# A change to a kernel

A Trainium2 kernel in raw Bass. Each change is traced through the code before it is run; then its result is given, and at the end why.

## The inputs

From the reference program:

~~~python
D_MODEL = 1024
BATCH = 1
SEQ = 512
DEPTH = 2
N_MIXERS = 2
EPS = 1e-6
ATTN_HEADS = 16
ATTN_KV_HEADS = 4
ATTN_HEAD_DIM = D_MODEL // ATTN_HEADS
ATTN_GROUP = ATTN_HEADS // ATTN_KV_HEADS
WINDOW = 128
BLOCK = 128
ROPE_THETA = 500000.0
ROPE_DIM = ATTN_HEAD_DIM // 4
Q_W = ATTN_HEADS * ATTN_HEAD_DIM
KV_W = ATTN_KV_HEADS * ATTN_HEAD_DIM
MEM_LEN = 256
MEM_HEADS = 4
MEM_HEAD_DIM = 128
MEM_W = MEM_HEADS * MEM_HEAD_DIM
LRU_WIDTH = D_MODEL
LRU_BLOCKS = 8
LRU_BLOCK_DIM = LRU_WIDTH // LRU_BLOCKS
LRU_C = 8.0
CONV_WIDTH = 4
CONV_LEFT = (CONV_WIDTH - 1) // 2
ATTN_IN_W = Q_W + 2 * KV_W + MEM_W
LRU_IN_W = 2 * LRU_WIDTH + MEM_W
MIX_OUT_W = Q_W + MEM_W
D_FF = 4 * D_MODEL
NEG = -1e30
GRID_W = 64
WIN_H_MAX = 8
WIN_W = 16
COL_BLOCK = 16
COL_SLAB = 32
NA_HEADS = 8
NA_HEAD_DIM = 64
NA_WIDTH = NA_HEADS * NA_HEAD_DIM
GLA_HEADS = 4
GLA_DK = 64
GLA_DV = 128
GLA_QK_WIDTH = GLA_HEADS * GLA_DK
GLA_V_WIDTH = GLA_HEADS * GLA_DV
GLA_GATE_RANK = 16
GLA_TAU = 16.0
def setup_inputs(seed=0):
    out = dict(first_inputs(seed))
    for name, value in second_inputs(seed + 1).items():
        if name != "x":
            out[name + "_2"] = value
    return out
def setup_inputs(seed=0):
    import zlib
    import numpy as np
    out = dict(_drawn_inputs(seed))
    spreads = {}
    factors = {'mem_norm': 7.019,
     'attn_sinks': 8.0,
     'lru_ba': 36.867,
     'lru_bx': 8.0,
     'ffn1_norm_2': 4.528,
     'na_rpb_2': 3.245,
     'na_gain_2': 16.299,
     'gla_gain_2': 27.004,
     'ffn2_norm_2': 6.389,
     'b_gate_f_2': 2.939,
     'b_gate_b_2': 2.746}
    for name, (base, spread) in spreads.items():
        noise = np.random.default_rng([zlib.crc32(name.encode()), seed]).standard_normal(out[name].shape)
        drawn = base * np.exp(spread * noise) if base else spread * noise
        out[name] = __import__('jax').numpy.asarray(drawn.astype(out[name].dtype))
    for name, factor in factors.items():
        out[name] = (out[name] * factor).astype(out[name].dtype)
    return out
~~~

## The kernel

This version passes the check below. Parts that the changes do not touch are left out, as marked.

~~~python
import itertools
import math
import numpy as np
import concourse.bass as bass
from concourse import mybir
F32 = mybir.dt.float32
F32R = mybir.dt.float32r
I32 = mybir.dt.int32
U8 = mybir.dt.uint8
ALU = mybir.AluOpType
ACT = mybir.ActivationFunctionType
AX_X = mybir.AxisListType.X
P = 128
D = 1024
DT = D // P
S = 512
SB = S // P
MEM = 256
DEPTH = 2
# ... lines 20 to 22 left out
WIN_HEADS, WIN_KV, WIN_GROUP, WIN_D = 16, 4, 4, 64
MEM_HEADS, MEM_D = 4, 128
CONV = 4
ROWS, COLS = 8, 64
CB = 16
SLAB_C = 32
NCB = COLS // CB
# ... lines 30 to 33 left out
SLAB_T = 16
BANK = 512
# ... lines 36 to 43 left out
NA_OFF = [int(np.clip(j * CB - 8, 0, COLS - SLAB_C)) - j * CB for j in range(NCB)]
# ... lines 45 to 49 left out
    def __init__(self, name, kind, slabs, tiles, blocks, layer=None, group=None, norm=None, next_norm=None, src=None,
                 alpha=None, last=False, tile0=0):
        self.name, self.kind, self.slabs, self.tiles, self.blocks = name, kind, slabs, tiles, blocks
        self.ktiles = tiles // blocks
        self.layer, self.group, self.src, self.alpha, self.tile0 = layer, group, src, alpha, tile0
        self.norm = norm
        self.next_norm = next_norm
        self.last = last
# ... lines 58 to 89 left out
    at = dict(slab=0, hid=0, swi=0)
    for p in ph:
        p.at = dict(at)
# ... lines 93 to 100 left out
for _p, _next in zip(PHASES, PHASES[1:] + [None]):
# ... lines 102 to 106 left out
BY_NAME = {_p.name: _p for _p in PHASES}
MEM_SLAB = BY_NAME["memk0"].at["slab"]
MEM_SLABS = 8
IN_TILES = (10, 8, 0, 2, 4, 6, 12, 14)
GATED_TILES = (12, 13, 14, 15, 8, 9, 10, 11, 16, 17, 18, 19, 0, 1, 4, 5, 20, 21, 22, 23, 2, 3, 6, 7)
# ... lines 112 to 121 stand in the diff
KEYS = 1
SUB = 64
CODES = 32
GLINK = 2
SPREAD = (4, 5, 2, 3)
# ... lines 127 to 136 left out
def program(nc, a, out):
    def sem(name):
        return nc.alloc_semaphore(name)
    base = 16512
    KB = 1024
# ... lines 142 to 148 left out
    w_hi = at("w_hi", [2, SLAB_T * P], F32R, o_spl)
    w_lo = at("w_lo", [2, SLAB_T * P], F32R, o_spl + 16 * KB)
    eps_ones = at("eps_ones", [P], F32, o_mem)
    mk = [at(f"mk{l}", [MEM_HEADS, MEM], F32, o_mem + 8 * l * KB) for l in range(DEPTH)]
    mv = [at(f"mv{l}", [MEM // P, MEM_HEADS * MEM_D], F32, o_mem + (8 * l + 4) * KB) for l in range(DEPTH)]
# ... lines 154 to 157 left out
    mem_hi = at("mem_hi", [DT, MEM], F32R, o_big + 48 * KB)
    mem_lo = at("mem_lo", [DT, MEM], F32R, o_big + 72 * KB)
# ... lines 160 to 201 left out
    nk = at("nk", [4, S], F32, o_big + 56 * KB)
# ... lines 203 to 221 left out
    ident = const("ident", [P])
# ... lines 223 to 231 left out
    tmp = const("tmp", [2, S])
# ... lines 233 to 240 left out
    rec = const("rec", [4])
# ... lines 242 to 257 left out
    ps = nc.alloc_psum_tensor("ps", [P, 8, BANK], F32)
# ... lines 259 to 267 left out
    lo_done = sem("lo_done")
    mm_done = sem("mm_done")
    evac = sem("evac")
    mv_mm = sem("mv_mm")
# ... lines 272 to 292 left out
    r_ready = sem("r_ready")
    silu_done = sem("silu_done")
    hval = sem("hval")
    hid_h = sem("hid_h")
    hid_ready = sem("hid_ready")
    s_ready = sem("s_ready")
    s_read = sem("s_read")
    mx_done = sem("mx_done")
    nm_ready = sem("nm_ready")
    sm_ready = sem("sm_ready")
    exp_done = sem("exp_done")
    esink_done = sem("esink_done")
    pt_psum = sem("pt_psum")
# ... lines 306 to 313 stand in the diff
    ot_ready = sem("ot_ready")
    rope_step = sem("rope_step")
    rope_sc = sem("rope_sc")
# ... lines 317 to 319 left out
    rope_done = sem("rope_done")
# ... lines 321 to 401 left out
    Q = 4
    EV0 = 2 * Q
    def wait_all_dense(eng, slab):
        eng.wait_ge(evac, EV0 + Q * slab)
    class Unit:
        pass
    def window_units():
        us = []
        for pair, half, b in itertools.product(range(2), range(2), range(SB)):
            u = Unit()
            kbs = [k for k in (b - 1, b, b + 1) if 0 <= k < SB]
            u.nk, u.d, u.kind, u.wide, u.nh, u.s_bank = len(kbs), WIN_D, "window", True, 4, 0
            k0 = kbs[0] * P
            heads = [(g, 2 * half + i) for g in range(2) for i in range(2)]
            u.q = [proj[g * WIN_D:(g + 1) * WIN_D, pair * 4 + i, b * P:(b + 1) * P] for g, i in heads]
            u.k = [proj[g * WIN_D:(g + 1) * WIN_D, 8 + pair, k0:k0 + u.nk * P] for g, i in heads]
            u.mask = win_mask[:, (kbs[0] - b + 1) * P:(kbs[0] - b + 1 + u.nk) * P]\
                .unsqueeze(1).to_broadcast([P, 2, u.nk * P])
# ... lines 420 to 426 stand in the diff
            u.lo = mixA_lo[:, t0:t0 + 2, b * P:(b + 1) * P]
            us.append(u)
        return us
    def memory_units(l):
        us = []
        q0, nh = ((12, 4), (16, 2))[l]
        hi, lo, t0 = ((mixA_hi, mixA_lo, 8), (mixM_hi, mixM_lo, 0))[l]
        for b, h0 in itertools.product(range(SB), range(0, MEM_HEADS, nh)):
            u = Unit()
            u.nk, u.d, u.kind, u.layer, u.nh = MEM // P, MEM_D, "memory", l, nh
            u.q = [proj[:, q0 + h0 + i, b * P:(b + 1) * P] for i in range(nh)]
            u.k = [mk[l][:, h0 + i, :] for i in range(nh)]
# ... lines 439 to 448 left out
        us = []
# ... lines 450 to 473 left out
    SECTIONS = {"window": window_units() + memory_units(0), "mem1": memory_units(1),
                "near0": near_units(0), "near1": near_units(1)}
    un = fin = 0
    for name, us in SECTIONS.items():
# ... lines 478 to 482 left out
    def score_sb(u):
        if u.n < 2:
            return sc_first[u.n][:]
        rows = sc_n if u.kind == "near" else sc_m if u.kind == "memory" and u.layer else sc
        return rows[:, u.n % 2, :, 0:u.nk * P]
    def turned(u):
        if u.kind == "memory" and u.layer:
            return pt_m[:, u.n % 2].rearrange("p b h k -> p b (h k)")
        return (pt_n if u.kind == "near" else pt)[:, u.n % 2, 0:u.nk, :]
    def turned_ps(u):
        if u.nh == 2:
# ... lines 494 to 499 stand in the diff
        return ps[:, u.s_bank:u.s_bank + u.nh // 2, :].rearrange("p b (h k) -> p (b h) k", h=2)
    def score_pieces(u, i):
# ... lines 502 to 514 stand in the diff
        return o_all[:, u.j, :] if u.kind == "near" else tmp[:, u.f % 2, :]
    def out_sb(u):
        o = out_row(u)
        return o[:, u.half * 256:u.half * 256 + 256] if u.kind == "near" else o[:, 0:u.ntile * P]
    NVT = {}
    NVT["window"], NVT["gla0"], NVT["near0"], NVT["gla1"], NVT["near1"] = 0, 2, 2 + 2, 2 + 6, 2 + 8
    OUT2_AT = [BY_NAME[f"out2_{l}"].at["slab"] for l in range(DEPTH)]
    GATED_AT = [BY_NAME[f"in2_{l}"].at["slab"] for l in range(DEPTH)]
    def gated_tile(t):
        n = GATED_TILES[t]
        if n >= 20:
            return (nq, nk)[n % 4 // 2][:, 2 + n % 2, :]
# ... lines 527 to 541 left out
    def _(sp):
# ... lines 543 to 549 left out
        sp.dma_start(ident[:], a["ident"]).then_inc(const_in, 16)
        sp.dma_start(na_mask[:], a["na_mask"]).then_inc(const_in, 16)
        for p in PHASES:
            w = p.tiles * P
            if p.name == "in1_1":
                sp.wait_ge(o_psum, SECTIONS["window"][-1].n + 1)
                sp.dma_start(wg_lru[:], a["gates"][:, 0:4].rearrange("p n w -> p n w")).then_inc(wg_in[0], 16)
                for j in range(p.slabs):
                    s = MIX_IN + j
                    sp.wait_ge(lo_done, s - 1)
# ... lines 560 to 564 left out
            with sp.Fori(1 if p.name == "in1_0" else 0, p.slabs // 2) as i:
                for q in range(2):
                    sp.wait_ge(lo_done, 2 * i + (p.at["slab"] + q - 1))
# ... lines 568 to 574 left out
    def _(pool):
        pool.memset(neg_half[:], -0.5).then_inc(half_set, 1)
        def rope_halves(n):
# ... lines 578 to 581 left out
            pool.wait_ge(evac, EV0 + Q * (n + 2))
            t0 = ROPE_TILES[2 * n]
            for lane in (0, WIN_D):
                for to, src in ((lane, lane + 8), (lane + 8, lane)):
# ... lines 586 to 591 stand in the diff
            return (DT - 1) * (n - 1) - 4 * (n > gained(MIX_NEXT))
        def squares(n, wait, own=DT):
            pool.wait_ge(ss_mm, n)
# ... lines 595 to 647 left out
        def exponents(l):
            pool.wait_ge(gs_done, l + 1)
            for s, H in enumerate(STEPS):
# ... lines 651 to 654 left out
                for part in range(2):
                    to = dec[:, decay_slot(s), part].rearrange("p f s -> p (f s)").rearrange("p (n u h) -> p n u h", u=2, h=H)
# ... lines 657 to 665 left out
        def near(l):
# ... lines 667 to 669 left out
            def bias(u):
                off = NA_OFF[u.j] + 16
# ... lines 672 to 683 left out
            pool.wait_ge(evac, EV0 + Q * (GATED_AT[l] + 4))
# ... lines 685 to 690 left out
                                            [:, :, c0:c0 + SLAB_C])
                last.then_inc(vg_ready, 1)
            for u in us[2:]:
# ... lines 694 to 699 stand in the diff
                squares(n, lambda m: pool.wait_ge(evac, 3 * m + half_out(0, 0)), 4)
                for b in range(4):
                    pool.wait_ge(half_sq, b + 1)
                    pool.wait_ge(ssq_ready, 4 + b + DT * n)
                    pool.tensor_tensor(ssq[:], ssq[:], tmp[:, b % 2, :], ALU.add).then_inc(ssq_ready, 1)
# ... lines 705 to 709 left out
            if p.kind == "resid" and p.last:
                e = Q // p.blocks
                n, wait = gained(p.next_norm), lambda m: pool.wait_ge(evac, e * m + (EV0 + Q * p.at["slab"] + e))
                if p.name in ("out2_0", "out2_1"):
                    wait = lambda m: pool.wait_ge(evac, m + (EV0 + Q * (p.at["slab"] + 2) + 1))
# ... lines 715 to 718 left out
    TERMS = ((0, 0), (0, 1), (1, 0))
    @blk.tensor
    def _(pe):
# ... lines 722 to 734 left out
        def memory_sums():
            pe.wait_ge(mem_sq_done, 1)
            pe.matmul(ps[:, 6, 0:MEM], ones[:], mem_sq[:, 0, :], start=True, stop=True).then_inc(mem_ss, 1)
# ... lines 738 to 751 left out
        def product(p, src, ready=None, base_ready=0, rms=None):
            s0 = p.at["slab"]
            def slab(i, q, between=None):
                pe.wait_ge(lo_done, 2 * i + (s0 + q + 1))
                if not (isinstance(i, int) and s0 + 2 * i + q < 2):
                    pe.wait_ge(evac, 2 * Q * i + (EV0 + Q * (s0 + q - 1)))
                order = [(b, k) for b in range(p.blocks) for k in range(p.ktiles)]
                for b, k in order:
# ... lines 760 to 763 left out
                    to = ps[:, 2 * q + b, :]
# ... lines 765 to 767 left out
                    if k == p.ktiles - 1:
                        last.then_inc(mm_done, Q // p.blocks)
# ... lines 770 to 788 left out
        def first_out(q, k0, k1):
            s = MEM_SLAB + MEM_SLABS + q
            if k0 == 0:
# ... lines 792 to 798 stand in the diff
                                     (mixA_hi, mixA_lo)[xp][:, k, :], start=(k == 0 and m == 0),
                                     stop=(k == 11 and m == 2))
            if k1 == 12:
                last.then_inc(mm_done, Q)
        def gated_out(l, m):
# ... lines 804 to 806 left out
            if b == 0:
                pe.wait_ge(lo_done, s + 1)
            if m < 2:
                pe.wait_ge(evac, EV0 + Q * OUT2_AT[l])
            else:
                pe.wait_ge(evac, EV0 + Q * OUT2_AT[l] + m - 1)
# ... lines 813 to 817 left out
            last.then_inc(mm_done, 1)
        def near_out(p):
            l, s0 = p.layer - 2, p.at["slab"] + 2
            by_row = dict(j=NCB, r=ROWS)
            pe.wait_ge(ot_ready, SECTIONS[f"near{l}"][-1].f + 1)
            for m in range(DT):
                q, b = m // 4, m % 4
                if b == 0:
                    pe.wait_ge(lo_done, s0 + q + 1)
                if m == 6:
                    pe.wait_ge(evac, EV0 + Q * s0)
                to = ps[:, m, :].rearrange("p (r j c) -> p r j c", j=NCB, c=CB)
                for k in range(4):
                    t = (b * 4 + k) * P
                    parts = (mixN_hi[:, k, :].rearrange("p (j r c) -> p r j c", **by_row),
                             mixN_lo[:, :, k, :].rearrange("p j (r c) -> p r j c", r=ROWS))
                    for n, (wp, xp) in enumerate(TERMS):
# ... lines 835 to 867 stand in the diff
                pe.wait_ge(s_read, u.n)
            if u.kind == "memory" and u.layer == 0:
                pe.wait_ge(evac, EV0 + Q * (MEM_SLAB + 4))
            if u.n == 8:
                pe.wait_ge(rope_done, 10)
            for i, (bank, col, off, n) in score_order(u):
                o, keys = ps[:, bank, col:col + n], u.k[i]
                if u.kind == "near":
                    o = o.rearrange("p (r c) -> p r c", c=SLAB_C)
                else:
                    keys = keys[:, off:off + n]
# ... lines 879 to 887 stand in the diff
                for i in range(u.nh):
                    last = pe.transpose(turned_ps(u)[:, kb, i * P:(i + 1) * P],
                                        score_sb(u)[:, i, kb * P:(kb + 1) * P], ident[:])
            last.then_inc(pt_psum, 1)
        def weigh(u):
            pe.wait_ge(pt_ready, u.n + 1)
            if u.n:
                pe.wait_ge(o_ready, u.n)
            for i in range(u.nh):
                for kb in range(u.nk):
                    last = pe.matmul(ps[:, u.o_bank, u.o_col + i * u.d:u.o_col + (i + 1) * u.d],
# ... lines 899 to 914 stand in the diff
                                     turned(u)[:, kb, 2 * g * P:2 * (g + 1) * P], start=(kb == 0), stop=(kb == u.nk - 1))
            last.then_inc(o_psum, 1)
        def turn_out(u):
            if u.kind == "near":
                pe.wait_ge(on_ready, u.nf + 1)
            else:
                pe.wait_ge(o_ready, u.n + 1)
            if u.f:
                pe.wait_ge(ot_ready, u.f)
            for t in range(u.ntile):
                last = pe.transpose(ps[:, u.ot_bank, u.ot_col + t * P:u.ot_col + (t + 1) * P],
                                    out_row(u)[:, t * P:(t + 1) * P], ident[:])
            last.then_inc(ot_psum, 1)
        def attention(us):
# ... lines 929 to 934 stand in the diff
                    scores(us[n + 2])
                if n in OUT_FILL and n + 2 >= len(us):
# ... lines 937 to 944 stand in the diff
                    weigh(u)
                if n in OUT_FILL and n + 2 < len(us):
                    first_out(*OUT_FILL[n])
# ... lines 948 to 950 left out
            pe.wait_ge(ot_ready, us[-1].f + 1)
        def half_slab(s, b, bank, ready=None):
            for k in range(DT):
                if ready is not None:
# ... lines 955 to 960 left out
            last.then_inc(mm_done, Q // 2)
        def gated(p):
# ... lines 963 to 965 left out
            def block(t):
                s, b = s0 + 2 + t // 2, t % 2
                if b == 0:
                    pe.wait_ge(lo_done, s + 1)
                if t < 2:
                    pe.wait_ge(gy_done, 2 * l + 2)
                else:
                    pe.wait_ge(evac, EV0 + Q * (s - 1) + Q // 2 * (b + 1))
                half_slab(s, b, 6 + b)
            def levels(j):
                s = j - 1
                if j == 0:
                    pe.wait_ge(gprep, l + 1)
                    pe.wait_ge(evac, EV0 + Q * (s0 + 2))
# ... lines 980 to 1011 left out
            def turn_gated():
                pe.wait_ge(evac, EV0 + Q * (s0 + 6))
# ... lines 1014 to 1133 left out
        def first_projection(p):
# ... lines 1135 to 1144 left out
            for j in range(p.slabs):
# ... lines 1146 to 1149 left out
                bank = 2 * (j % 2)
                if j == p.slabs - 1:
                    bank = 6
# ... lines 1153 to 1264 left out
        def gate_products(l, norm):
# ... lines 1266 to 1268 left out
            for d in range(2):
                for f in range(2):
                    for b in range(SB):
                        row, col = slice(CODES * b, CODES * (b + 1)), (2 * d + f) * P
# ... lines 1273 to 1300 left out
    def _(act):
        def split_high(s, q, w, i=0, stride=0):
            act.wait_ge(slab_in[q], 16 * (s // 2 + 1) + 8 * stride * i)
            if not (isinstance(i, int) and s < 2):
                act.wait_ge(mm_done, Q * (s - 1) + Q * stride * i)
            act.activation(w_hi[:, q, 0:w], w_raw[:, q, 0:w], ACT.Copy).then_inc(hi_done, 1)
        def pick(t, j):
            return t[:, bass.ds(j, 1), :].rearrange("p a s -> p (a s)")
        def each_slab(p, epilogue, first=0, after=None):
            s0, n2 = p.at["slab"], p.slabs // 2
            w = max(p.tiles, p.next_tiles) * P
            def body(i, split):
                for q in range(2):
                    ahead = p.name == "out1_0" and isinstance(i, int) and i == q == 0
                    if ahead:
                        act.wait_ge(slab_in[0], 16 * (s0 // 2 + 2))
                        act.wait_ge(mm_done, Q * (s0 + 1))
                        for n, done in enumerate((out_hi, hi_done)):
                            h = slice(6 * P * n, 6 * P * (n + 1))
                            act.activation(w_hi[:, 0, h], w_raw[:, 0, h], ACT.Copy).then_inc(done, 1)
# ... lines 1321 to 1336 left out
        def epilogue(p):
            s0 = p.at["slab"]
            def relu2(i, q):
                for b in range(2):
                    j = 4 * i + (2 * q + b)
                    act.wait_ge(hval, j + (p.at["hid"] + 1))
                    act.activation(pick(hid_hi, j), tmp[:, b, :], ACT.Copy).then_inc(hid_h, 1)
            def swiglu(i, q):
                j = 2 * i + q
                act.wait_ge(evac, 2 * Q * i + (EV0 + Q * (s0 + q) + 2))
                act.activation(tmp[:, 0, :], tmp[:, 0, :], ACT.Silu).then_inc(silu_done, 1)
                act.wait_ge(hval, j + (p.at["hid"] + 1))
                act.activation(pick(hid_hi, j), tmp[:, 1, :], ACT.Copy).then_inc(hid_h, 1)
            def resid(i, q):
                if not p.last or p.next_norm == NORMS - 1:
                    return
                for b in range(p.blocks):
                    m = 2 * p.blocks * i + (p.blocks * q + b)
                    act.wait_ge(evac, 2 * Q * i + (EV0 + Q * (s0 + q) + Q // p.blocks * (b + 1)))
                    act.wait_ge(vec_in, 16)
                    g = vec[:, bass.ds(m + (VEC["norm"] + DT * p.next_norm), 1)]
                    act.activation(pick(xg_hi, m), pick(x, m), ACT.Copy, scale=g).then_inc(xg_h, 1)
# ... lines 1359 to 1370 left out
        def memory_high():
            for k in range(DT):
                act.wait_ge(mem_g, k + 1)
                act.activation(mem_hi[:, k, :], mem_raw[:, k, :], ACT.Copy).then_inc(mem_h, 1)
        def first_tables(slab):
# ... lines 1376 to 1380 left out
            if slab == 2:
# ... lines 1382 to 1385 left out
                act.activation(mem_rms, ps[:, 6, 0:MEM], ACT.Sqrt, bias=eps_c[:], scale=1.0 / D).then_inc(mem_rt, 1)
# ... lines 1387 to 1391 left out
        def exponentials(u, n):
            s_ = score_sb(u)
            act.wait_ge(nm_ready, u.n + 1)
            if n >= 2:
                act.wait_ge(rec_done, u.n - 1)
            for i in range(u.nh):
                last = act.activation(s_[:, i, :], s_[:, i, :], ACT.Exp, bias=nmx[:, u.n % 2, i:i + 1],
                                      accum_out=rowsum[:, u.n % 2, i:i + 1])
            last.then_inc(exp_done, 1)
            if u.kind == "window":
                act.wait_ge(sm_ready, u.n + 1)
                act.activation(esink[:, u.n % 2, :], smx[:, u.n % 2, :], ACT.Exp).then_inc(esink_done, 1)
        def take_turned(u, n):
            act.wait_ge(pt_psum, u.n + 1)
            if n >= 2:
# ... lines 1407 to 1434 stand in the diff
            for n, dst in enumerate(dsts):
                act.wait_ge(vt_psum, n0 + n + 1)
                act.activation(dst, ps[:, 4 + n % 2, :], ACT.Copy).then_inc(vt_ready, 1)
        def mixer():
            lam = lam_s
            def split(s):
                split_high(s, s % 2, SLAB_T * P)
# ... lines 1442 to 1486 left out
            def high(n):
                act.wait_ge(y_done, n + 1)
                act.activation(mixL_hi[:, n, :], l_y[:, n % 2, :], ACT.Copy).then_inc(y_hi, 1)
            def next_high(h, b):
                m = 4 * h + b
                act.wait_ge(evac, half_out(h, b))
                if h:
                    if b >= 2:
                        act.wait_ge(ssq_ready, DT * gained(MIX_NEXT) + 3 + b)
                    act.activation(tmp[:, b % 2, :], x[:, m, :], ACT.Square).then_inc(half_sq, 1)
                act.activation(xg_hi[:, m, :], x[:, m, :], ACT.Copy, scale=v("norm", DT * MIX_NEXT + m)).then_inc(xg_h, 1)
# ... lines 1498 to 1535 left out
        def gated(p):
# ... lines 1537 to 1570 left out
            def turned_gated(half):
                act.wait_ge(vt_psum, NVT[f"gla{l}"] + half + 1)
                bank = turn_bank(half)
# ... lines 1574 to 1583 left out
            def turned_values(j):
                act.wait_ge(vt_psum, NVT[f"near{l}"] + j + 1)
                bank = (2, 4)[j % 2]
# ... lines 1587 to 1692 left out
    def _(dve):
        def pick(t, j):
            return t[:, bass.ds(j, 1), :].rearrange("p a s -> p (a s)")
        def split_low(s, q, w, i=0, stride=0):
            dve.wait_ge(hi_done, (s + 1) + stride * i)
            dve.tensor_tensor(w_lo[:, q, 0:w], w_raw[:, q, 0:w], w_hi[:, q, 0:w].bitcast(F32), ALU.subtract)\
                .then_inc(lo_done, 1)
# ... lines 1700 to 1719 left out
        def epilogue(p):
# ... lines 1721 to 1725 left out
            def first_scaled(i, q):
                j, us = 2 * i + q, SECTIONS["window"]
                bank = 6 if j == p.slabs - 1 else 2 * q
# ... lines 1729 to 1736 left out
            def buffers_free(i, q):
                dve.wait_ge(lo_done, 2 * i + (s0 + q + 2))
            def relu2(i, q):
                buffers_free(i, q)
                for b in range(2):
                    block_done(i, q, b)
                    dve.tensor_tensor(tmp[:, b, :], ps[:, 2 * q + b, :], r_bc[:], ALU.mult).then_inc(evac, Q // 2)
# ... lines 1744 to 1752 left out
            def swiglu(i, q):
                j = 2 * i + q
                buffers_free(i, q)
                for b in range(2):
                    block_done(i, q, b)
                    dve.tensor_tensor(tmp[:, b, :], ps[:, 2 * q + b, :], r_bc[:], ALU.mult).then_inc(evac, Q // 2)
                read(i, q, 1)
                dve.wait_ge(silu_done, j + (p.at["swi"] + 1))
                dve.tensor_tensor(tmp[:, 1, :], tmp[:, 0, :], tmp[:, 1, :], ALU.mult).then_inc(hval, 1)
# ... lines 1762 to 1764 left out
            def resid(i, q):
                bank = 2 * q
                if p.name == "out1_0" and isinstance(i, int) and i == 0:
                    bank = 6 + q
# ... lines 1769 to 1773 left out
                if p.name == "out1_0" and isinstance(i, int) and i == q == 0:
# ... lines 1775 to 1778 left out
                    dve.tensor_tensor(w_lo[:, 0, 6 * P:12 * P], w_raw[:, 0, 6 * P:12 * P],
                                      w_hi[:, 0, 6 * P:12 * P].bitcast(F32), ALU.subtract).then_inc(lo_done, 1)
# ... lines 1781 to 1821 left out
        def first_tables(slab):
# ... lines 1823 to 1831 left out
            if slab == 3:
                memory_gains()
            if slab == 4:
# ... lines 1835 to 1851 stand in the diff
                dve.wait_ge(pt_psum, u.n - 1)
            s_ = score_sb(u)
            if u.kind == "near":
                dve.wait_ge(bias_ready, u.bias)
            if u.wide:
                for g in range(2):
                    last = dve.scalar_tensor_tensor(out=s_[:, 2 * g:2 * g + 2, :], in0=score_ps(u)[:, g], scalar=u.scale,
                                                    in1=u.mask, op0=ALU.mult, op1=ALU.add)
            elif u.mask is not None:
                last = dve.scalar_tensor_tensor(out=s_, in0=score_ps(u), scalar=u.scale, in1=u.mask, op0=ALU.mult,
                                                op1=ALU.add)
            else:
                last = dve.tensor_scalar(s_, score_ps(u), u.scale, None, ALU.mult)
            last.then_inc(s_read, 1)
            dve.wait_ge(s_read, u.n + 1)
            dve.tensor_reduce(mx[:, 0:u.nh], s_, AX_X, ALU.max).then_inc(mx_done, 1)
            dve.wait_ge(mx_done, u.n + 1)
            if n >= 2:
                dve.wait_ge(exp_done, u.n - 1)
                if u.kind == "window":
                    dve.wait_ge(esink_done, u.n - 1)
            if u.kind == "window":
                sinks = nsink[:, u.sink:u.sink + 4]
                dve.scalar_tensor_tensor(out=nmx[:, u.n % 2, :], in0=mx[:], scalar=-1.0, in1=sinks, op0=ALU.mult,
                                         op1=ALU.min).then_inc(nm_ready, 1)
                dve.wait_ge(nm_ready, u.n + 1)
                dve.tensor_tensor(smx[:, u.n % 2, :], nmx[:, u.n % 2, :], sinks, ALU.subtract)\
                    .then_inc(sm_ready, 1)
            else:
                dve.tensor_scalar(nmx[:, u.n % 2, 0:u.nh], mx[:, 0:u.nh], -1.0, None, ALU.mult).then_inc(nm_ready, 1)
# ... lines 1882 to 1902 stand in the diff
            dve.tensor_tensor(out_sb(u).rearrange("p (h d) -> p h d", h=u.nh),
                              ps[:, u.o_bank, u.o_col:u.o_col + u.nh * u.d].rearrange("p (h d) -> p h d", h=u.nh),
                              rec[:, 0:u.nh].unsqueeze(2).to_broadcast([P, u.nh, u.d]), ALU.mult).then_inc(o_ready, 1)
        def near_var(u):
            dve.wait_ge(nss_done, u.nf + 1)
            dve.tensor_scalar(nvar[:], nss[:], 1.0 / (NA_HEADS * NA_D), EPS, ALU.mult, ALU.add).then_inc(nvar_done, 1)
        def near_scale(u):
            dve.wait_ge(npow_done, u.nf + 1)
            dve.wait_ge(o_ready, u.n + 1)
            dve.tensor_scalar(out_row(u), out_row(u), npow[:], None, ALU.mult).then_inc(on_ready, 1)
        def finish(u, between=None):
            dve.wait_ge(ot_psum, u.f + 1)
            src = ps[:, u.ot_bank, u.ot_col:u.ot_col + u.ntile * P]
            if u.kind == "near":
                parts = [(src[:, t * P:(t + 1) * P], u.hi[t], u.lo[t],
                          v("na_gain", 4 * (u.nf // NCB) + t)) for t in range(4)]
                for s_, hi, lo, g in parts:
                    last = dve.tensor_scalar(hi, s_, g, None, ALU.mult)
# ... lines 1921 to 1927 stand in the diff
                last.then_inc(ot_ready, 1)
# ... lines 1929 to 1959 stand in the diff
        rope_n = [0]
        def rope_link(ins):
            rope_n[0] += 1
# ... lines 1963 to 1986 left out
        def rope(n):
# ... lines 1988 to 1991 left out
            dve.tensor_tensor(tmp[:, n % 2, :], rope_r[:, n % 2, :], rope_sin[:], ALU.mult).then_inc(rope_t, 1)
# ... lines 1993 to 1995 left out
            dve.tensor_tensor(tile, tile, tmp[:, n % 2, :], ALU.add).then_inc(rope_done, 1)
# ... lines 1997 to 2018 left out
        def mixer():
# ... lines 2020 to 2026 left out
            def read(s, bank, tile):
                for b in range(2):
                    dve.wait_ge(mm_done, Q * s + Q // 2 * (b + 1))
# ... lines 2030 to 2156 left out
        def gate_logits(l):
            dve.wait_ge(z_mm, l + 1)
            for d in range(2):
                for f in range(2):
                    col = (2 * d + f) * P
# ... lines 2162 to 2180 left out
        def gated(p):
# ... lines 2182 to 2185 left out
            def evict(t):
                dve.wait_ge(mm_done, Q * s0 + Q // 2 * (t + 1))
                bank = t if t < 4 else 6 + t % 2
                to, src, r = gated_tile(t), ps[:, bank, :], r_bc[:]
                if GATED_TILES[t] < 4:
                    to = to.rearrange("p (j r c) -> p r j c", r=ROWS, **shape)
                    src, r = (v_.rearrange("p (r j c) -> p r j c", **shape) for v_ in (src, r))
# ... lines 2193 to 2208 left out
            def place(j):
                s = j - 1
                for half in range(2):
                    dve.wait_ge(a_psum, places + 2 * j + half + 1)
                    bank, heads = level_bank(j, half), slice(2 * half, 2 * half + 2)
                    src = ps[:, bank:bank + 2, :]
# ... lines 2215 to 2235 left out
            def scale(half):
                dve.wait_ge(gr_mm, 2 * l + half + 1)
                dve.wait_ge(gy_raw, 2 * l + half + 1)
                bank, h = SPREAD[2 * half], slice(2 * half, 2 * half + 2)
# ... lines 2240 to 2356 left out
        both = v("norm", DT * (MID + 1), DT)
# ... lines 2358 to 2484 left out
    row = np.zeros((DEPTH, NA_HEADS, 15, RPB_W), np.float32)
# ... lines 2486 to 2502 left out
    tiles = [t for t0 in (0, 2, 8, 4, 10, 6, 12, 14, 16, 18) for t in (t0, t0 + 1)]
# ... lines 2504 to 2543 left out
~~~

## The check

Each version is built for the chip and then run in the instruction-level simulator with its race detector on. The run must end, and the outputs must be finite and agree with the reference within bounds. A version can fail by a data race, a semaphore race, a deadlock, NaN or inf, wrong values, a read of memory that it has not written, or a refusal by the build. The simulator fills memory that was never written with NaN and refuses most reads of bytes that still belong to an earlier tile. The race detector takes semaphore waits and drains, with what follows from them, as order. Queue order serves between TensorE's matmuls and transposes, except in the row-tile case below; on another engine it does not order a compute instruction's write after an earlier compute instruction's read, whatever the distance. It also counts as data races, when nothing orders them, two engines on one PSUM bank and 32-partition quadrant, reads included; two matmuls from different row tiles of one tiling mode into one bank and quadrant; and two Pool instructions in which different Q7 cores both read or both write the same 16 partitions, the cores being counted from each operand's start partition. A wait on an engine's compute instruction covers its earlier compute instructions. Most reads of SBUF or PSUM bytes last written under another tensor's name are refused, padding included.

## Change 1, to the kernel above

~~~diff
--- before.py
+++ after.py
@@ -112,10 +112,9 @@
 NEAR_BLOCKS = ((16, 17), (18, 19)) + ((),) * 6
 NEAR_OUT = ((), (), (0,), (1,), (2,), (3,), (4,), (5,))
 ROPE_TILES = (8, 9, 0, 1, 2, 3, 4, 5, 6, 7)
-MEM_UNITS = (0, 3, 7, 8, 11, 12, 15, 16)
-MEM_SPLITS = {0: 2, 3: 3, 8: 4, 11: 6, 12: 7, 16: 8, 17: 9}
-MEM_AHEAD = {11: 5}
-OUT_FILL = {17: (0, 0, 4), 18: (0, 4, 8), 19: (1, 0, 4)}
+WINDOWS = 16
+MEM_SPLITS = {1: 2, 3: 3, 7: 4, 8: 5, 9: 6, 11: 7, 15: 8, 16: 9}
+OUT_FILL = {16: (0, 0, 3), 17: (0, 3, 6), 18: (0, 6, 8), 19: (1, 0, 4)}
 STEPS = [256, 128] + LEVELS
 NSTEP = len(STEPS)
 NPROD = NSTEP + 1
@@ -306,8 +305,8 @@
     pt_ready = sem("pt_ready")
     o_psum = sem("o_psum")
     den_done = sem("den_done")
-    rec_read = sem("rec_read")
     rec_done = sem("rec_done")
+    norm_done = sem("norm_done")
     o_ready = sem("o_ready")
     ot_psum = sem("ot_psum")
     ot_hi = sem("ot_hi")
@@ -420,7 +419,7 @@
             u.scale = WIN_D ** -0.5
             u.v = [[vtok_w[:, kb, (2 * pair + g) * WIN_D:(2 * pair + g + 1) * WIN_D] for g in range(2)] for kb in kbs]
             u.sink = (2 * pair + half) * 4
-            u.pt_bank, u.o_bank, u.o_col, u.ot_bank, u.ot_col = 4, 7, 0, 7, 256
+            u.pt_bank, u.o_bank, u.o_col = 4, 7, 0
             u.last, u.ntile = True, 2
             t0 = 4 * pair + 2 * half
             u.hi = mixA_hi[:, t0:t0 + 2, b * P:(b + 1) * P]
@@ -494,6 +493,8 @@
             return ps[:, u.pt_bank, :].rearrange("p (b c) -> p b c", b=u.nk)
         return ps[:, u.pt_bank:u.pt_bank + u.nk, :]
     def score_ps(u):
+        if u.wide and u.nk == 3:
+            return ps[:, 0:3, :].rearrange("p b k -> p (b k)").rearrange("p (g h k) -> p g h k", g=2, h=2)
         if u.wide:
             return ps[:, 0:4, :].rearrange("p (g b) k -> p g (b k)", g=2)[:, :, 0:2 * u.nk * P]\
                 .rearrange("p g (h k) -> p g h k", h=2)
@@ -502,13 +503,17 @@
         w = u.nk * P
         if not u.wide:
             return [(u.s_bank + i // 2, i % 2 * w, 0, w)]
-        a, b = i % 2 * w, (i % 2 + 1) * w
-        cuts = [a] + [c for c in (BANK,) if a < c < b] + [b]
-        return [(i // 2 * 2 + c // BANK, c % BANK, c - a, d - c) for c, d in zip(cuts, cuts[1:])]
+        if u.nk == 2:
+            return [(i // 2 * 2, i % 2 * w, 0, w)]
+        a, b = i * w, (i + 1) * w
+        cuts = [a] + [c for c in (BANK, 2 * BANK) if a < c < b] + [b]
+        return [(c // BANK, c % BANK, c - a, d - c) for c, d in zip(cuts, cuts[1:])]
     def score_order(u):
         pieces = [(i, piece) for i in range(u.nh) for piece in score_pieces(u, i)]
         if u.kind == "memory":
             return pieces
+        if u.nk == 3:
+            return [pieces[n] for n in (2, 5, 0, 3, 1, 4)]
         half = len(pieces) // 2
         return [piece for pair in zip(pieces[:half], pieces[half:]) for piece in pair]
     def out_row(u):
@@ -586,6 +591,12 @@
                     pool.dma_start(rope_r[to:to + 8, :, :], proj[src:src + 8, t0:t0 + 2, :]).then_inc(rope_in, 16)
         for n in range(len(ROPE_TILES) // 2):
             rope_halves(n)
+        def normalise(u):
+            pool.wait_ge(rec_done, u.n + 1)
+            s_ = score_sb(u)
+            for i in range(u.nh):
+                last = pool.tensor_scalar(s_[:, i, :], s_[:, i, :], rec[:, i:i + 1], None, ALU.mult)
+            last.then_inc(norm_done, 1)
         def tile(m):
             return x[:, bass.ds(m, 1), :].rearrange("p a s -> p (a s)")
         def sq_base(n):
@@ -694,6 +705,8 @@
                 bias(u)
             for j in range(NCB):
                 inv_root(NCB * l + j)
+        for u in SECTIONS["window"][:WINDOWS]:
+            normalise(u)
         for p in PHASES:
             if p.name == "out1_1":
                 n = gained(MIX_NEXT)
@@ -792,7 +805,7 @@
                 pe.wait_ge(lo_done, s + 1)
                 if q == 0:
                     pe.wait_ge(evac, EV0 + Q * s)
-                    pe.wait_ge(ot_ready, SECTIONS["window"][15].f + 1)
+                    pe.wait_ge(ot_ready, SECTIONS["window"][WINDOWS - 1].f + 1)
             for k in range(k0, k1):
                 for m, (wp, xp) in enumerate(TERMS):
                     last = pe.matmul(ps[:, 6 + q, :], (w_hi, w_lo)[wp][:, q, k * P:(k + 1) * P],
@@ -835,33 +848,33 @@
                         last = pe.matmul(to, (w_hi, w_lo)[wp][:, q, t:t + P], parts[xp],
                                          start=(k == 0 and n == 0), stop=(k == 3 and n == 2))
                 last.then_inc(mm_done, 1)
-        def memory_slab(n):
+        def memory_half(t):
+            n, h = t // 2, t % 2
             s, l, part = MEM_SLAB + n, n // 4, n % 4
-            pe.wait_ge(evac, EV0 + Q * s)
+            pe.wait_ge(evac, EV0 + Q * s + Q // 2 * h)
+            to = ps[:, 3, 0:MEM]
             if part < 2:
                 pe.wait_ge(mem_ready, DT)
                 pe.wait_ge(lo_done, s + 1)
-                for b in range(2):
-                    for k in range(DT):
-                        for m, (wp, xp) in enumerate(TERMS):
-                            t = (b * DT + k) * P
-                            last = pe.matmul(ps[:, 6, b * MEM:(b + 1) * MEM], (w_hi, w_lo)[wp][:, part, t:t + P],
-                                             (mem_hi, mem_lo)[xp][:, k, :], start=(k == 0 and m == 0),
-                                             stop=(k == DT - 1 and m == 2))
-                last.then_inc(mm_done, Q)
+                for k in range(DT):
+                    for m, (wp, xp) in enumerate(TERMS):
+                        at_ = (h * DT + k) * P
+                        last = pe.matmul(to, (w_hi, w_lo)[wp][:, part, at_:at_ + P], (mem_hi, mem_lo)[xp][:, k, :],
+                                         start=(k == 0 and m == 0), stop=(k == DT - 1 and m == 2))
+                last.then_inc(mm_done, Q // 2)
                 return
             m = part - 2
-            pe.wait_ge(lo_done, MEM_SLAB + 4 * l + 4)
             for q in range(2):
+                pe.wait_ge(lo_done, MEM_SLAB + 4 * l + 3 + q)
                 for k in range(4):
-                    kk = 4 * q + k
+                    kk, at_ = 4 * q + k, k * BANK + h * MEM
                     for n_, (wp, xp) in enumerate(TERMS):
-                        last = pe.matmul(ps[:, 6, :], (mem_hi, mem_lo)[xp][:, kk, m * P:(m + 1) * P],
-                                         (w_hi, w_lo)[wp][:, q, k * BANK:(k + 1) * BANK],
+                        last = pe.matmul(to, (mem_hi, mem_lo)[xp][:, kk, m * P:(m + 1) * P],
+                                         (w_hi, w_lo)[wp][:, q, at_:at_ + MEM],
                                          start=(kk == 0 and n_ == 0), stop=(kk == 7 and n_ == 2))
-                if m:
+                if m and h:
                     last.then_inc(mm_done, Q)
-            if not m:
+            if not (m and h):
                 last.then_inc(mv_mm, 1)
         def scores(u):
             if u.n:
@@ -879,9 +892,10 @@
                 last = pe.matmul(o, u.q[i], keys, start=True, stop=True)
             last.then_inc(s_ready, 1)
         def turn_probs(u):
-            pe.wait_ge(exp_done, u.n + 1)
-            if u.kind == "window" and u.nk == 3:
-                pe.wait_ge(evac, EV0 + Q * (MEM_SLAB + sum(m < u.n for m in MEM_UNITS)))
+            if u.kind == "window":
+                pe.wait_ge(norm_done, u.n + 1)
+            else:
+                pe.wait_ge(exp_done, u.n + 1)
             if u.n:
                 pe.wait_ge(pt_ready, u.n)
             for kb in range(u.nk):
@@ -899,16 +913,9 @@
                                      turned(u)[:, kb, i * P:(i + 1) * P], u.v[kb][i], start=(kb == 0), stop=(kb == u.nk - 1))
             last.then_inc(o_psum, 1)
         def weigh_window(u):
-            pe.wait_ge(rec_done, u.n + 1)
+            pe.wait_ge(pt_ready, u.n + 1)
             if u.n:
-                pe.wait_ge(o_ready, u.n)
-            for i in range(2):
-                for g in range(2):
-                    h = 2 * g + i
-                    last = pe.matmul(ps[g * WIN_D:(g + 1) * WIN_D, u.ot_bank, u.ot_col + i * P:u.ot_col + (i + 1) * P],
-                                     rec[:, h:h + 1].to_broadcast([P, WIN_D]), ident[:], start=True, stop=True)
-            last.then_inc(ot_psum, 1)
-            pe.wait_ge(pt_ready, u.n + 1)
+                pe.wait_ge(ot_ready, u.n)
             for kb in range(u.nk):
                 for g in range(2):
                     last = pe.matmul(ps[g * WIN_D:(g + 1) * WIN_D, u.o_bank, u.o_col:u.o_col + 2 * P], u.v[kb][g],
@@ -929,6 +936,7 @@
             for u in us[:2]:
                 if us is not SECTIONS["window"]:
                     scores(u)
+            memory_half(0)
             for n, u in enumerate(us):
                 turn_probs(u)
                 if n + 2 < len(us):
@@ -937,8 +945,8 @@
                     first_out(*OUT_FILL[n])
                 if n and us[n - 1].kind == "memory":
                     turn_out(us[n - 1])
-                if n in MEM_UNITS:
-                    memory_slab(MEM_UNITS.index(n))
+                if 1 <= n < WINDOWS:
+                    memory_half(n)
                 if u.kind == "window":
                     weigh_window(u)
                 else:
@@ -1407,28 +1415,11 @@
                 act.wait_ge(o_psum, u.n - 1)
             act.activation(turned(u), turned_ps(u), ACT.Copy).then_inc(pt_ready, 1)
         def attention(us):
-            if us is not SECTIONS["window"]:
-                exponentials(us[0], 0)
             for n, u in enumerate(us):
-                alone = u.kind == "window" and n not in MEM_UNITS
-                if alone:
-                    take_turned(u, n)
                 if n + 1 < len(us):
                     exponentials(us[n + 1], n + 1)
-                if not alone:
-                    take_turned(u, n)
-                if us is SECTIONS["window"] and n in MEM_AHEAD:
-                    split = MEM_SLAB + MEM_AHEAD[n]
-                    split_high(split, split % 2, SLAB_T * P)
-                if u.kind == "window":
-                    act.wait_ge(o_psum, u.n + 1)
-                    if n:
-                        act.wait_ge(o_ready, u.n)
-                    else:
-                        act.wait_ge(rope_done, 10)
-                    act.activation(tmp[:, 1, 0:2 * P], ps[:, u.ot_bank, u.ot_col:u.ot_col + 2 * P], ACT.Copy)\
-                        .then_inc(rec_read, 1)
-                if us is SECTIONS["window"] and n in MEM_SPLITS:
+                take_turned(u, n)
+                if n in MEM_SPLITS:
                     split = MEM_SLAB + MEM_SPLITS[n]
                     split_high(split, split % 2, SLAB_T * P)
         def values(dsts, n0):
@@ -1835,17 +1826,19 @@
                 memory_low()
             if slab == 6:
                 rope(8)
-        def memory_slab(n):
+        def memory_half(t):
+            n, h = t // 2, t % 2
             s, l, part = MEM_SLAB + n, n // 4, n % 4
-            if part == 2:
-                dve.wait_ge(mv_mm, l + 1)
+            src = ps[:, 3, 0:MEM]
+            if part < 2:
+                dve.wait_ge(mm_done, Q * s + Q // 2 * (h + 1))
+                dve.tensor_copy(mk[l][:, 2 * part + h, :], src).then_inc(evac, Q // 2)
+                return
+            if part == 3 and h:
+                dve.wait_ge(mm_done, Q * (s + 1))
             else:
-                dve.wait_ge(mm_done, Q * (s + 1))
-            if part < 2:
-                dve.tensor_copy(mk[l][:, 2 * part:2 * part + 2, :].rearrange("p h k -> p (h k)"), ps[:, 6, :])\
-                    .then_inc(evac, Q)
-            else:
-                dve.tensor_copy(mv[l][:, part - 2, :], ps[:, 6, :]).then_inc(evac, Q)
+                dve.wait_ge(mv_mm, 3 * l + 2 * (part - 2) + h + 1)
+            dve.tensor_copy(mv[l][:, part - 2, h * MEM:(h + 1) * MEM], src).then_inc(evac, Q // 2)
         def front(u, n):
             dve.wait_ge(s_ready, u.n + 1)
             if n >= 2:
@@ -1882,21 +1875,23 @@
         def inverse_window(u):
             dve.wait_ge(exp_done, u.n + 1)
             dve.wait_ge(esink_done, u.n + 1)
+            if u.n:
+                dve.wait_ge(rec_done, u.n)
             dve.tensor_tensor(den[:], rowsum[:, u.n % 2, :], esink[:, u.n % 2, :], ALU.add).then_inc(den_done, 1)
             dve.wait_ge(den_done, u.n + 1)
+            if u.n:
+                dve.wait_ge(norm_done, u.n)
             dve.reciprocal(rec[:], den[:]).then_inc(rec_done, 1)
         def finish_window(u):
-            dve.wait_ge(rec_read, u.n + 1)
             dve.wait_ge(o_psum, u.n + 1)
-            o = tmp[:, 0, 0:2 * P]
-            dve.tensor_tensor(o, ps[:, u.o_bank, u.o_col:u.o_col + 2 * P], tmp[:, 1, 0:2 * P], ALU.mult).then_inc(o_ready, 1)
+            o = ps[:, u.o_bank, u.o_col:u.o_col + 2 * P].rearrange("p (t q) -> p t q", t=2)
+            dve.tensor_copy(u.hi, o).then_inc(o_ready, 1)
             dve.wait_ge(o_ready, u.n + 1)
-            o = o.rearrange("p (t q) -> p t q", t=2)
-            dve.tensor_copy(u.hi, o).then_inc(ot_hi, 1)
-            dve.wait_ge(ot_hi, u.f + 1)
             dve.tensor_tensor(u.lo, o, u.hi.bitcast(F32), ALU.subtract).then_inc(ot_ready, 1)
         def back(u):
             dve.wait_ge(exp_done, u.n + 1)
+            if u.n == WINDOWS:
+                dve.wait_ge(norm_done, WINDOWS)
             dve.reciprocal(rec[:, 0:u.nh], rowsum[:, u.n % 2, 0:u.nh]).then_inc(rec_done, 1)
             dve.wait_ge(rec_done, u.n + 1)
             dve.wait_ge(o_psum, u.n + 1)
@@ -1921,7 +1916,7 @@
                 last.then_inc(ot_hi, 1)
                 if between is not None:
                     between()
-                dve.wait_ge(ot_hi, u.f + 1)
+                dve.wait_ge(ot_hi, u.f + 1 - WINDOWS)
                 for s_, hi, lo, g in parts:
                     last = dve.scalar_tensor_tensor(out=lo, in0=s_, scalar=g, in1=hi.bitcast(F32), op0=ALU.mult,
                                                     op1=ALU.subtract)
@@ -1929,31 +1924,23 @@
             else:
                 s_ = src.rearrange("p (t q) -> p t q", t=u.ntile)
                 dve.tensor_copy(u.hi[0], s_).then_inc(ot_hi, 1)
-                dve.wait_ge(ot_hi, u.f + 1)
+                dve.wait_ge(ot_hi, u.f + 1 - WINDOWS)
                 dve.tensor_tensor(u.lo[0], s_, u.hi[0].bitcast(F32), ALU.subtract).then_inc(ot_ready, 1)
         def attention(us):
-            for n, u in enumerate(us[:2]):
-                if us is not SECTIONS["window"]:
-                    front(u, n)
-            if us is SECTIONS["window"]:
-                inverse_window(us[0])
+            inverse_window(us[0])
             for n, u in enumerate(us):
+                if n + 1 < WINDOWS:
+                    inverse_window(us[n + 1])
                 if n + 2 < len(us):
                     front(us[n + 2], n + 2)
-                if us is SECTIONS["window"] and n in MEM_AHEAD:
-                    split = MEM_SLAB + MEM_AHEAD[n]
-                    split_low(split, split % 2, SLAB_T * P)
-                if us is SECTIONS["window"] and n in MEM_UNITS:
-                    memory_slab(MEM_UNITS.index(n))
-                if u.kind == "window":
+                if n < WINDOWS:
+                    memory_half(n)
                     finish_window(u)
-                    if us[n + 1].kind == "window":
-                        inverse_window(us[n + 1])
                 else:
                     back(u)
-                    if n and us[n - 1].kind != "window" and us[n - 1].last:
+                    if n > WINDOWS:
                         finish(us[n - 1])
-                if us is SECTIONS["window"] and n in MEM_SPLITS:
+                if n in MEM_SPLITS:
                     split = MEM_SLAB + MEM_SPLITS[n]
                     split_low(split, split % 2, SLAB_T * P)
             finish(us[-1])
~~~

### Trace

1. Hunks in order.
- Constants: `MEM_UNITS` and `MEM_AHEAD` go. `WINDOWS = 16` comes, with new `MEM_SPLITS` and `OUT_FILL`.
- Semaphores: `rec_read` removed, `norm_done` added.
- Window units lose `ot_bank`/`ot_col`.
- `score_ps`/`score_pieces`/`score_order`: three-block windows pack into banks 0-2.
- Pool: `normalise(u)` scales the score rows by `rec`.
- `first_out`: the same wait, renamed.
- PE: `memory_half(t)` uses bank 3, columns 0:256, with `mm_done`, `mv_mm` and `evac` in halves.
- PE: `turn_probs` waits on `norm_done`. `weigh_window` loses the reciprocal matmuls, their `ot_psum` increment and the `o_ready` wait.
- ACT: `attention` loses the copy into `tmp` and is reordered.
- DVE: `memory_half`, `inverse_window`, `finish_window`, `back`, the `ot_hi` waits in `finish`, and the loop.

2. Score packing. For nk=3, w=384, so the pieces are: 0 = head 0, bank 0, 0:384; 1 = head 1, bank 0, 384:512; 2 = head 1, bank 1, 0:256; 3 = head 2, bank 1, 256:512; 4 = head 2, bank 2, 0:128; 5 = head 3, bank 2, 128:512. The columns tile 1536 exactly, and the `score_ps` view matches them. For nk=2 the banks are 0 and 2, as the other view reads. Bank 3 is free of window scores.

3. Row tiles. Do different groups share a bank? Heads 0 and 1 have K on partitions 0-63, heads 2 and 3 on 64-127. The order is 2, 5, 0, 3, 1, 4. Pieces 2 (lower row tile) and 3 (upper) both write bank 1 over all quadrants, with pieces 5 and 0 between them and no wait in the loop. The Trainium skill's PSUM page says software must keep row tiles off one bank at the same time, while its TensorE page has MATMULs start and end in program order. Under the check's rule this pair is a possible race. The chosen order puts 256 + 384 + 384 columns from the start of piece 2 to the start of piece 3. It stays open.

4. Memory halves. PE issues t=0 before the loop and t=n for n=1..15. DVE takes t=n at each n<16.
- Half t waits for t halves in `evac`, for example `EV0 + Q*MEM_SLAB + 14` at t=7.
- `mm_done` for parts 0 and 1 rises by 2 per half. For part 3, h=1, it rises by Q twice, after halves that touch only `mv_mm`.
- `mv_mm` reaches 1, 2, 3 for layer 0 and 4, 5, 6 for layer 1. DVE waits `3*l + 2*(part-2) + h + 1` give the same values.

5. Splits. Split 2 at n=1 needs `mm_done` Q*(MEM_SLAB+1), which t=1 supplies. Split 3 at n=3 is met by t=3, and t=4 then needs lo for slabs 2 and 3. Splits 4 and 5 at n=7 and 8 follow t=7. Split 6 at n=9 follows t=9, split 7 at n=11 follows t=11, and split 8 at n=15 follows t=15. `first_out` at n=16 needs split 8, done at DVE n=15, and `q=1` at n=19 needs split 9 from n=16. This schedule makes progress.

6. Normalisation. DVE raises `rec_done` to u.n+1, Pool waits for it, scales in place and raises `norm_done`, then PE transposes. `rec` is rewritten only after `dve.wait_ge(norm_done, u.n)`, and by `back` for unit 16 after `norm_done` 16. `den` is guarded by `rec_done` u.n. `front` overwrites the score row after `pt_psum`, which follows the normalise. Operands are SBUF, so Pool may take them.

7. First window trips. ACT n=0 runs `exponentials(1)` and then `take_turned(0)`. DVE runs `inverse_window(0)`, then `inverse_window(1)`, needing `exp_done` 2 and `norm_done` 1. PE runs transposes 0, scores 2, then weigh 0. `finish_window(0)` needs `o_psum` 1 and raises `ot_ready` to 1. `weigh_window(1)` waits `ot_ready` 1, which protects bank 7 from both DVE reads. At n=15 `ot_ready` reaches 16.

8. What went with the removed matmuls? The old `weigh_window` ended them with `last.then_inc(ot_psum, 1)`, sixteen increments over the windows. The new one raises only `o_psum`. In the printed code the remaining `ot_psum` increment is in `turn_out`, reached for memory and near units.

9. Who waits on `ot_psum`? `finish` opens with `dve.wait_ge(ot_psum, u.f + 1)`, between two hunks and unaltered. What is u.f for unit 16? Its assignment is left out, but `turn_out` waits `ot_ready, u.f`, `first_out` waits for `window[15].f + 1`, and window units keep `u.last = True`. The diff also subtracts WINDOWS from the `ot_hi` target for exactly this numbering. So u.f counts windows and is 16 for the first memory unit.

10. Run the tail. PE n=17 issues `turn_out(us[16])`: it waits `ot_ready` 16, met, and raises `ot_psum` to 1. DVE n=17 runs `back(us[17])`, then `finish(us[16])`, which waits `ot_psum >= 17`. PE at n=18 reaches `turn_out(us[17])`, which waits `ot_ready >= 17`. That increment comes only from `finish(us[16])`. PE cannot issue another `ot_psum` increment, so the count stays at 1 and both engines stop. Old counts were 16 from windows plus 1, which met 17.

11. Could a left-out line supply sixteen increments? Nothing printed does so, and the removed line was the one that matched the old total. The `ot_hi` wait was rebased and the `ot_psum` wait was not.

12. Remaining places. `rec_read` has no printed user left. Bank 6, now used at n=16, is protected by `ot_ready` 16, which follows ACT's reads of windows 14 and 15.

13. Ranking. The bank 1 pair from two row tiles occurs earlier, in unit 1, but PE issues in order with two long pieces between, so a report of it is less sure. The `ot_psum` shortfall stops every schedule at the first memory finish. The forecast is a hang, with the row-tile race as the main alternative.

Verdict before the run: it deadlocks (chance of passing: 3 in 100).

### Result

The version failed with a data race.

~~~text
PsumBankConflict: PSUM bank conflict (core 0): PE WRITE(ps) and the earlier PE WRITE(ps) both use PSUM bank 1, partitions 0-31, and nothing orders them: the earlier instruction is PE instruction #399 and engine PE is only synchronized with PE instructions through #374. PSUM collision: two Tensor Engine matmuls from different row tiles (stationary operands at SBUF partitions 0 and 64, tiling mode 64x128) write the same PSUM bank quadrant (partitions 0-127 and 0-127) without ordering. The PE array runs different row tiles of one tiling mode concurrently; on trn2 this is NRT error 1004 (PSUM_COLLISION) at 4 or more fp32 columns per matmul and silently wrong sums at 1-2 columns.
Prior Instruction I-2198 :  PE Matmult wait:S[s_read]>=1 out=[dt.float32@ps_set+512:[[4096, 128], [1, 256]]] in=[dt.float32@proj_68_set+4224:[[12288, 64], [1, 256]], dt.float32@proj_68_set+640:[[12288, 64], [1, 128]]] start_tensor_calc=True stop_tensor_calc=True tile_size=(64, 128) tile_position=(0, 0) 
Current Instruction I-2201 :  PE Matmult out=[dt.float32@ps_set+768:[[4096, 128], [1, 256]]] in=[dt.float32@proj_68_set+790528:[[12288, 64], [1, 256]], dt.float32@proj_68_set+786560:[[12288, 64], [1, 128]]] start_tensor_calc=True stop_tensor_calc=True tile_size=(64, 128) tile_position=(64, 0) 
~~~

## Trying a fix

Step 3 found this: I-2198 is piece 2 at `ps_set+512`, I-2201 piece 3 at `ps_set+768`, both in bank 1; #399 lies past #374. A repair must order the pair, as the packing forces sharing. Steps 8 to 10 found a second fault, the `ot_psum` target, mended too.

~~~diff
--- before.py
+++ after.py
@@ -308,4 +308,5 @@
     rec_done = sem("rec_done")
     norm_done = sem("norm_done")
+    s_low = sem("s_low")
     o_ready = sem("o_ready")
     ot_psum = sem("ot_psum")
@@ -890,5 +891,10 @@
                 else:
                     keys = keys[:, off:off + n]
+                shared = u.kind == "window" and u.nk == 3 and bank == 1
+                if shared and i == 2:
+                    pe.wait_ge(s_low, u.n // 2 + 1)
                 last = pe.matmul(o, u.q[i], keys, start=True, stop=True)
+                if shared and i == 1:
+                    last.then_inc(s_low, 1)
             last.then_inc(s_ready, 1)
         def turn_probs(u):
@@ -1907,5 +1913,5 @@
             dve.tensor_scalar(out_row(u), out_row(u), npow[:], None, ALU.mult).then_inc(on_ready, 1)
         def finish(u, between=None):
-            dve.wait_ge(ot_psum, u.f + 1)
+            dve.wait_ge(ot_psum, u.f + 1 - WINDOWS)
             src = ps[:, u.ot_bank, u.ot_col:u.ot_col + u.ntile * P]
             if u.kind == "near":
~~~

Piece 3 now waits for piece 2's completion. Three-block windows are units 1, 2, 5, 6 and so on, so `u.n // 2 + 1` counts 1, 2, 3, 4, and the increment always precedes its wait. `finish(us[16])` now waits for `ot_psum` 1, which `turn_out` supplies. The risk lies in left-out lines: another `ot_psum` waiter, or memory units whose scores touch bank 3 beside `memory_half`. A pass is likelier than not. Chance of passing: 66 in 100.

The patched version passed the check.

The run confirms the two edits together; the patched version was not run on a chip. The wait on `s_low` cures the row-tile fault: it holds piece 3 and the later PE instructions until piece 2 completes. The packing stays. The `ot_psum` hunk was not tested alone and rests on left-out numbering of `u.f`, as the trace says. The forecast's risks in left-out lines did not show.

## Why change 1 failed

The deciding rule is the check's: queue order does not serve between two matmuls from different row tiles of one tiling mode into one bank and quadrant. Before the change, `i // 2 * 2 + c // BANK` kept heads 0 and 1 in banks 0-1 and heads 2 and 3 in banks 2-3, so no bank of a window's scores had writers from both row tiles.

For the other fault, a wait for a count must fall with the increments that a change removes.

The Trainium skill's PSUM page gives error 1004 for such overlapping writes. Whether this pair overlaps on a chip is unclear (not run): piece 5, of 384 columns, uses piece 3's row tile first, and matmuls start and end in program order.

The trace in hindsight. Step 3 found the exact pair but called it only "a possible race" and left it open. It measured distance, "256 + 384 + 384 columns", as if the pieces ran one after another, although different row tiles can run concurrently. Step 13 called the report "less sure" because of "two long pieces between". The check excepts such row-tile pairs from queue order and gives no allowance for distance. With no wait between the pieces in the loop of `scores`, the report was certain in unit 1. That comes long before the first memory finish, so the race had to lead the forecast; step 13 saw that it occurs earlier but ranked it below the hang.

The second fault, in steps 8 to 10, was reasoned soundly from the printed lines, though the failing run did not reach it. The patched version has the rebased wait, and the hang itself was not run.

To carry over. When a change packs matmul outputs more tightly, list for each PSUM bank the row tile of every writer. Two matmuls from different row tiles of one tiling mode into one bank and quadrant need an order that comes from a completion wait or a drain, however many matmuls are issued in between.
